# A change to a kernel

A Trainium2 kernel in raw Bass. Each change is traced through the code before it is run; then its result is given, and at the end why.

## The inputs

From the reference program:

~~~python
D_MODEL = 1024
BATCH = 1
SEQ = 256
DEPTH = 2
DEC_BATCH = 8
DEC_SEQ = 1
PAST_LEN = 2048
PAGE_SIZE = 128
N_RET_LAYERS = (DEPTH + 1) // 2
N_HG_LAYERS = DEPTH // 2
RET_HEADS = 4
RET_DK = D_MODEL // RET_HEADS
RET_DV = 2 * D_MODEL // RET_HEADS
RET_QK = RET_HEADS * RET_DK
RET_V = RET_HEADS * RET_DV
HG_EXPAND = 128
HG_HEADS = D_MODEL // HG_EXPAND
HG_DK = HG_EXPAND
HG_DV = D_MODEL // HG_HEADS
HG_W = HG_HEADS * HG_DK
D_FF = 2816
N_EXPERTS = 8
TOP_K = 2
D_FF_EXPERT = 3584
CHUNK = 64
ROPE_THETA = 10000.0
NORM_EPS = 1e-6
GN_EPS = 1e-5
kernel_name = "retnet_hgrn2_hybrid_moe_step"
F32 = jnp.float32
_drawn_inputs = setup_inputs
def setup_inputs(seed: int = 0) -> dict:
    key = jax.random.key(seed)
    ks = jax.random.split(key, 24)
    nrm = lambda k, shape, s: jax.random.normal(k, shape, F32) * s
    d = D_MODEL
    return {
        "x_prompt": nrm(ks[0], (BATCH, SEQ, d), 1.0),
        "x_sample": nrm(ks[1], (DEC_BATCH, DEC_SEQ, d), 1.0),
        "state_retention": nrm(ks[2], (N_RET_LAYERS, DEC_BATCH, RET_HEADS, RET_DK, RET_DV), 0.1),
        "state_hgrn": nrm(ks[3], (N_HG_LAYERS, DEC_BATCH, HG_HEADS, HG_DK, HG_DV), 0.5),
        "norm_mix_g": 1.0 + nrm(ks[4], (DEPTH, d), 0.02),
        "norm_ffn_g": 1.0 + nrm(ks[5], (DEPTH, d), 0.02),
        "final_norm_g": 1.0 + nrm(ks[6], (d,), 0.02),
        "ret_w_in": nrm(ks[7], (N_RET_LAYERS, d, 2 * RET_QK + 2 * RET_V), d ** -0.5),
        "ret_gn_g": 1.0 + nrm(ks[8], (N_RET_LAYERS, RET_V), 0.02),
        "ret_w_out": nrm(ks[9], (N_RET_LAYERS, RET_V, d), RET_V ** -0.5),
        "hg_w_in": nrm(ks[10], (N_HG_LAYERS, d, 4 * HG_W), d ** -0.5),
        "hg_lb_param": 1.0 + nrm(ks[11], (DEPTH, HG_W), 0.1),
        "hg_norm_g": 1.0 + nrm(ks[12], (N_HG_LAYERS, HG_HEADS * HG_DV), 0.02),
        "hg_w_out": nrm(ks[13], (N_HG_LAYERS, HG_HEADS * HG_DV, d), (HG_HEADS * HG_DV) ** -0.5),
        "ffn_w_gate": nrm(ks[14], (N_RET_LAYERS, d, D_FF), d ** -0.5),
        "ffn_w_up": nrm(ks[15], (N_RET_LAYERS, d, D_FF), d ** -0.5),
        "ffn_w_down": nrm(ks[16], (N_RET_LAYERS, D_FF, d), D_FF ** -0.5),
        "moe_router": nrm(ks[17], (N_HG_LAYERS, d, N_EXPERTS), d ** -0.5),
        "moe_w_gate": nrm(ks[18], (N_HG_LAYERS, N_EXPERTS, d, D_FF_EXPERT), d ** -0.5),
        "moe_w_up": nrm(ks[19], (N_HG_LAYERS, N_EXPERTS, d, D_FF_EXPERT), d ** -0.5),
        "moe_w_down": nrm(ks[20], (N_HG_LAYERS, N_EXPERTS, D_FF_EXPERT, d), D_FF_EXPERT ** -0.5),
    }
def setup_inputs(seed=0):
    import zlib
    import numpy as np
    out = dict(_drawn_inputs(seed))
    spreads = {}
    factors = {}
    for name, (base, spread) in spreads.items():
        noise = np.random.default_rng([zlib.crc32(name.encode()), seed]).standard_normal(out[name].shape)
        drawn = base * np.exp(spread * noise) if base else spread * noise
        out[name] = __import__('jax').numpy.asarray(drawn.astype(out[name].dtype))
    for name, factor in factors.items():
        out[name] = (out[name] * factor).astype(out[name].dtype)
    return out
~~~

## The kernel

This version passes the check below. Parts that the changes do not touch are left out, as marked.

~~~python
from contextlib import ExitStack
import numpy as np
import concourse.bass as bass
from concourse import mybir
ALU = mybir.AluOpType
ACT = mybir.ActivationFunctionType
F32 = mybir.dt.float32
F32R = mybir.dt.float32r
I32 = mybir.dt.int32
U32 = mybir.dt.uint32
AX = mybir.AxisListType
P = 128
D = 1024
KD = D // P
NP_ = 256
NS = 8
NT = NP_ + NS
PAST = 2048
RH, RDK, RDV = 4, 256, 512
HH = 8
FF = 2816
FT = FF // P
NE, FE = 8, 3584
C = 96
ROUNDS = -(-NT // C)
CHUNK = 64
NEPS, GEPS = 1e-6, 1e-5
PIECE = 4096
RING = 7
DRING = 5
FPL = 4
UNITS = 4
EXPERT = (("g", 0, 0), ("g", 0, 1), ("u", 0, 0), ("u", 0, 1), ("g", 1, 0), ("g", 1, 1), ("u", 1, 0), ("u", 1, 1),
          ("d", 0, 0), ("d", 0, 1), ("g", 2, 0), ("g", 2, 1), ("u", 2, 0), ("u", 2, 1), ("d", 1, 0), ("d", 1, 1),
          ("g", 3, 0), ("u", 3, 0), ("d", 2, 0), ("d", 2, 1), ("d", 3, 0))
EP = len(EXPERT)
HALF = PIECE // 2
NHALF = 2 * EP
HSLOTS = 3
AHEAD = 2
CONST = {}
_at = 0
for _n, _w in (("ident", P), ("mean_d", P), ("eps", 2),
               ("cos", NT), ("sin", NT), ("dmask", RH * 256), ("dout", 2 * RH), ("mean_gn", P), ("ones", P), ("col_gn", 64), ("col_hg", 64), ("rowsel", 8 * P),
               ("ltri", P), ("slot", C), ("exp8", 8), ("valid", 3), ("reset", NP_), ("lvl", 7 * P)):
    CONST[_n] = (_at, _at + _w)
    _at += _w
NCONST = _at
FIRST = CONST["cos"][0]
def constants():
    c = np.zeros((P, NCONST), np.float32)
    def put(name, v):
        a, b = CONST[name]
        c[:v.shape[0], a:b] = v.reshape(v.shape[0], -1)
    f = np.float32
    half = RDK // 2
    inv = np.power(f(10000.0), -np.arange(half, dtype=f) / f(half)).astype(f)
    pos = np.concatenate([np.arange(NP_), PAST + np.zeros(NS)]).astype(f)
    ang = (pos[None, :] * inv[:, None]).astype(f)
    put("cos", np.cos(ang))
    put("sin", np.sin(ang))
    lg = np.log1p(-np.exp2(-5.0 - np.arange(RH)))
    s, t = np.arange(P)[:, None], np.arange(P)[None, :]
    scale = RDK ** -0.5
    dm = np.zeros((P, RH, 2, P))
# ... lines 66 to 73 left out
    put("dout", do.astype(f))
    put("ident", np.eye(P, dtype=f))
    put("mean_d", np.full((P, P), 1.0 / D, f))
    put("mean_gn", np.full((P, P), 1.0 / RDV, f))
    put("ones", np.ones((P, P), f))
    put("col_gn", np.broadcast_to(np.eye(8) / RDV, (P, 8, 8)).astype(f))
    put("col_hg", np.broadcast_to(np.eye(8) / P, (P, 8, 8)).astype(f))
    put("rowsel", np.broadcast_to(np.eye(8)[:, :, None], (8, 8, P)).astype(f))
    put("ltri", (s < t).astype(f))
    put("slot", np.broadcast_to(np.arange(C), (P, C)).astype(f))
    put("exp8", np.broadcast_to(np.arange(8), (P, 8)).astype(f))
    va = np.ones((P, 3), f)
# ... lines 86 to 89 left out
    for l in range(7):
        m = 1 << l
        lv[:, l] = (s // (2 * m) == t // (2 * m)) & (s % (2 * m) < m) & (t % (2 * m) >= m)
    put("lvl", lv)
    put("eps", np.broadcast_to(np.array([NEPS, GEPS]), (P, 2)).astype(f))
    return c
GAMMA = [float(np.float32(1.0 - 2.0 ** (-5 - h))) for h in range(RH)]
VEC = {"mix": 0, "ffn": 16, "gn": 32, "hgn": 48, "lb": 56}
NVEC = 72
RWI_ORDER = (0, 2, 4, 5, 1, 3, 6, 7, 8, 9, 10, 11)
QK_TILES = [[2 * h, 2 * h + 1, 8 + 2 * h, 9 + 2 * h] for h in range(RH)]
UNIT_START, UNIT_LAG = 9, 2
def units_after(tile):
    return [u for u in range(NS * RH) if UNIT_START + u * 11 // 10 == tile]
def fills():
    order = []
    add = order.append
# ... lines 107 to 112 left out
    def tile(kind, i):
        nonlocal n
        add(((kind, i), n % 4))
        n += 1
    m = 0
    def ret_tile(kind, i):
        nonlocal m
        add(((kind, i), m % 3))
        m += 1
# ... lines 122 to 182 left out
    for j in range(12):
        add((("tok", j), j % 6))
    add((("lg", 0), 6))
    add((("rk", 0), 7))
    count = [0] * 8
    out = {}
# ... lines 189 to 193 left out
def hybrid_step(nc, ins, outs):
    FILL, BANKS = fills()
    with ExitStack() as ctx:
        def sb(name, shape, dt=F32, scope=ctx):
            return scope.enter_context(nc.sbuf_tensor(name, shape, dt))
        def sem(name):
            return ctx.enter_context(nc.semaphore(name))
        cst = sb("cst", [P, NCONST])
        vec = sb("vec", [P, NVEC])
        lbt = sb("lbt", [P, 8, 8])
# ... lines 204 to 221 left out
        hide_parts = sb("hide_parts", [P, 2 * 8 * C], F32R)
        earena = sb("expert_arena", [P, 9776])
        ps = ctx.enter_context(nc.psum_tensor("ps", [P, 8, 512], F32))
        def piece(s):
            return ring[:, s * PIECE:(s + 1) * PIECE]
        def cc(name):
            a, b = CONST[name]
            return cst[:, a:b]
        ident, ones = cc("ident"), cc("ones")
        cos, sin = cc("cos"), cc("sin")
        dmask = cc("dmask").rearrange("p (h t) -> p h t", h=RH)
        dout = cc("dout").rearrange("p (s h) -> p s h", s=2)
        col_gn = cc("col_gn").rearrange("p (h m) -> p h m", h=8)
        col_hg = cc("col_hg").rearrange("p (h m) -> p h m", h=8)
        rowsel = cc("rowsel").rearrange("p (h m) -> p h m", h=8)
        lvl = cc("lvl").bitcast(I32).rearrange("p (l m) -> p l m", l=7)
        eps_n, eps_g = cc("eps")[:, 0:1], cc("eps")[:, 1:2]
        def part(tensor, a, *shape):
            n = int(np.prod(shape))
            v = tensor[:, a:a + n]
            if len(shape) == 2:
                return v.rearrange("p (a b) -> p a b", a=shape[0])
            if len(shape) == 3:
                return v.rearrange("p (a b c) -> p a b c", a=shape[0], b=shape[1])
            return v
# ... lines 247 to 291 left out
        fsmp = part(small, 64, 8, 8)
        tots = part(small, 128, 4, 8)
        x_tok = part(earena, 0, 3, D)
        h_tok = part(earena, 3072, 3, D)
        gsel = part(earena, 6144, 3, C)
        act_g = part(earena, 6432, D)
        hide = part(earena, 7456, D)
        frees_at = 9264
        gfin = cst[:, CONST["dmask"][0]:CONST["dmask"][1]]
        y_out = cst[:, CONST["rowsel"][0]:CONST["rowsel"][1]]
        xe_hi = part(xe_parts, 0, 8, C)
        xe_lo = part(xe_parts, 8 * C, 8, C)
        hide_hi = part(hide_parts, 0, 8, C)
        hide_lo = part(hide_parts, 8 * C, 8, C)
        RB = frees_at
        w_rt = part(earena, RB, 8, 8)
        lg = part(earena, RB + 64, 3, 8)
        prb = part(earena, RB + 88, 3, 8)
        m8 = part(earena, RB + 112, 3, 8)
        ix = earena[:, RB + 136:RB + 160].bitcast(U32).rearrange("p (a b) -> p a b", a=3)
        ixf = part(earena, RB + 160, 3, 8)
        oa = part(earena, RB + 184, 3, 8)
        ob = part(earena, RB + 208, 3, 8)
        mm_ = part(earena, RB + 232, 3, 8)
        rk = part(earena, RB + 256, 4, 8)
        r1 = part(earena, RB + 288, 3, 8)
        reff = part(earena, RB + 312, 3, ROUNDS * 8 + 8)
        wab = part(earena, RB + 440, 3, 4)
        va = part(earena, RB + 452, 2, 3)
        vt = part(earena, RB + 458, 2, 3)
        rowf = part(earena, RB + 464, 2, 3)
        rowi = earena[:, RB + 470:RB + 476].bitcast(U32).rearrange("p (a b) -> p a b", a=2)
        nrf = part(earena, RB + 476, 4)
        nri = earena[:, RB + 480:RB + 481].bitcast(I32)
        red3 = part(earena, RB + 484, 3)
        fsum = part(earena, RB + 488, 3)
        frs = part(earena, RB + 492, 3)
        ya = part(ring, 0, 3, D)
        yb = part(ring, 3072, 3, D)
        yf = part(ring, 6144, 3, D)
        ysq = part(ring, 9216, D)
        v_scr = nc.dram_tensor("v_scr", (NS, 2048), F32)
        i_scr = nc.dram_tensor("i_scr", (NS, D), F32)
        y_scr = nc.dram_tensor("y_scr", ((ROUNDS * NE + 1) * C, D), F32)
        s_x = sem("tokens_loaded")
        s_c = sem("constants_loaded")
        s_c2 = sem("further_constants_loaded")
        s_v = sem("vectors_loaded")
        bank_full = [sem(f"bank_full{b}") for b in range(8)]
        bank_free = [sem(f"bank_free{b}") for b in range(8)]
        arrived = [sem(f"piece_arrived{s}") for s in range(DRING)]
        moe_arrived = [sem(f"expert_piece_arrived{s}") for s in range(RING)]
        lb_in = sem("bound_shifted")
# ... lines 345 to 382 left out
        hu_new = sem("hunit_updated")
        hu_pe = sem("hunit_multiplied")
        hu_out = [sem(f"hunit_stored{j}") for j in range(2)]
        rt_in = sem("router_loaded")
        e_ok = sem("softmax_exp")
        mask_ok = sem("choice_ready")
        route_ok = sem("rounds_ready")
        rows_ok = sem("output_rows_ready")
        sel_ok = sem("selection_ready")
        xg_full = sem("gathered")
        xe_hi_ok = sem("expert_x_high")
        xe_ok = sem("expert_x_low")
        gate_ok = sem("expert_silu_ready")
        hide_ok = sem("expert_hidden_ready")
        t_full = sem("expert_hidden_turned")
        hide_hi_ok = sem("expert_hidden_high")
        hide_lo_ok = sem("expert_hidden_low")
        w_hi_ok = sem("expert_weights_high_ready")
        w_lo_ok = sem("expert_weights_low_ready")
# ... lines 402 to 412 left out
        def bank(name, parts=P):
            return ps[0:parts, FILL[name][0], :]
        def filled(eng, name):
            b, k = FILL[name]
            eng.wait_ge(bank_full[b], k + 1)
        def frees(ins, name):
            ins.then_inc(bank_free[FILL[name][0]], 1)
        def freed(eng, name):
            b, k = FILL[name]
            eng.wait_ge(bank_free[b], k + 1)
# ... lines 423 to 440 left out
        HG_ORDER = (1, 2, 0, 3)
# ... lines 442 to 447 left out
        NDENSE = len(dense)
# ... lines 449 to 471 left out
        NB = len(blocks)
        def block_raw(n):
            _, p_, off, nk, col, k0, k1, _ = blocks[n]
            v = piece(where[p_])[:, off:off + nk * 256].rearrange("p (k n) -> p k n", k=nk)
            return v[:, k0:k1, col:col + P]
        def block_part(tensor, n):
            _, _, _, _, _, k0, k1, _ = blocks[n]
            return tensor[:, n % FPL, 0:P * (k1 - k0)].rearrange("p (k n) -> p k n", k=k1 - k0)
        def block_closes(n):
            kind, _ = blocks[n][0]
            return kind != "fd" or blocks[n][6] + blocks[n][7] == FT
        moe_g = ins["moe_w_gate"][0].rearrange("e (k p) n -> p e k n", p=P)
        moe_u = ins["moe_w_up"][0].rearrange("e (k p) n -> p e k n", p=P)
        def moe_source(e, kind, c, z):
            if kind == "d":
                rows = ins["moe_w_down"][0][bass.ds(e, 1), D * c:min(D * c + D, FE), :]
                return rows.rearrange("e (p j) n -> p e (j n)", p=P)[:, :, PIECE * z:PIECE * z + PIECE]
            w = moe_g if kind == "g" else moe_u
            if c < 3:
                return w[:, bass.ds(e, 1), 4 * z:4 * z + 4, D * c:D * c + D]
            return w[:, bass.ds(e, 1), :, 3 * D:FE]
        def moe_dest(kind, c, t):
            v = piece(t % RING)
            if kind == "d":
                return v.rearrange("p (e n) -> p e n", e=1)
            return v.rearrange("p (e k n) -> p e k n", e=1, k=4 if c < 3 else 8)
        def half_raw(g):
            a = (g // 2 % RING) * PIECE + (g % 2) * HALF
            return ring[:, a:a + HALF]
        def half_lo(g):
            a = (g % 2) * HALF
            return ring_lo[g // 2 % RING][:, a:a + HALF]
        def half_hi(g):
            a = (g % HSLOTS) * HALF
            return w_hi_mem[:, a:a + HALF]
        def last_half(kind, c):
            return 2 * max(t for t, (k, c_, _) in enumerate(EXPERT) if (k, c_) == (kind, c)) + 1
        AFTER_G = {last_half("g", c) + AHEAD: c for c in range(4)}
        AFTER_U = {last_half("u", c) + AHEAD: c for c in range(4)}
        AFTER_T = {last_half("g", c + 1) + AHEAD: c for c in range(3)}
        AFTER_T3 = last_half("d", 2) - 2 + AHEAD
        AFTER_XB = last_half("d", 2) + AHEAD
        T_BANKS = 7
        def turned(c, z):
            return 2 * c + z + 1
        def bank_t(z):
            return ps[:, 6 + z, 0:4 * C].rearrange("p (a s) -> p a s", a=4)
        ret_in = ins["state_retention"][0].rearrange("b h (k p) e -> b h p k e", p=P)
        ret_out = outs["ret_s"][0].rearrange("b h (k p) e -> b h p k e", p=P)
        ret_pout = outs["ret_p"][0, 0].rearrange("h (k p) e -> h p k e", p=P)
        hg_in = ins["state_hgrn"][0].rearrange("b h d e -> b d h e")
        hg_out = outs["hg_s"][0].rearrange("b h d e -> b d h e")
        hg_pout = outs["hg_p"][0, 0].rearrange("h d e -> d h e")
        block = ctx.enter_context(nc.Block())
        V_STORES = (16, 48, 64, 96)
        def unit_of(u):
            return u % NS, u // NS
        @block.sync
        def _(sp):
            sp.wait_ge(s_x, 32)
            sp.wait_ge(s_c, 16)
            for n, (name, loads) in enumerate(dense):
                if n >= DRING:
                    filled(sp, last_tile[dense[n - DRING][0]])
                for src, k, w, off in loads:
                    dst = piece(n % DRING)[:, off:off + k * w].rearrange("p (k n) -> p k n", k=k)
                    sp.dma_start(dst, src).then_inc(arrived[n % DRING], 16)
                if n == 0:
                    sp.dma_start(cst[:, FIRST:], ins["consts"][:, FIRST:]).then_inc(s_c2, 16)
            def reused(e, t):
                prev = t - RING
                if prev < 0:
                    e, prev = e - 1, prev + EP
                sp.wait_ge(w_used, e * NHALF + (2 * prev + 2 + HSLOTS))
            def load_piece(e, t):
                kind, c, z = EXPERT[t]
                sp.dma_start(moe_dest(kind, c, t), moe_source(e, kind, c, z)).then_inc(moe_arrived[t % RING], 16)
            for t in range(EP):
                if t < DRING:
                    filled(sp, last_tile[dense[NDENSE - DRING + t][0]])
                elif t < RING:
                    filled(sp, ("hrs", 7))
                    sp.wait_ge(hs_store, 16)
                    freed(sp, ("kt", 3))
                    for j in range(2):
                        sp.wait_ge(hu_out[j], 16 * (NS // 2))
                else:
                    reused(0, t)
                load_piece(0, t)
            def expert(e, i):
                for t in range(EP):
                    reused(i, t)
                    load_piece(e, t)
            with sp.Fori(1, NE) as e:
                expert(e, e)
            sp.wait_ge(route_ok, 1)
            rounds = sp.value_load(nri[0:1, 0:1], min_val=1, max_val=ROUNDS)
            with sp.If(rounds > 1):
                with sp.Fori(1, rounds) as r:
                    with sp.Fori(0, NE) as e:
                        expert(e, r * NE + e)
        @block.gpsimd
        def _(pool):
            def load_state(u):
                b, h = unit_of(u)
                j = u % UNITS
                if u >= UNITS:
                    w = u - UNITS
                    pool.wait_ge(unit_pe, w + 1)
                    pool.wait_ge(unit_out[j], 16 * (u // UNITS))
                pool.dma_start(unit[:, j, 0:1024].rearrange("p (k e) -> p k e", k=2), ret_in[b, h])\
                    .then_inc(unit_s[j], 16)
# ... lines 584 to 605 left out
                        .then_inc(unit_out[w % UNITS], 16)
            filled(pool, ("so", 0))
            for h in range(UNITS):
                pool.wait_ge(unit_out[h], 16 * NS)
            pool.wait_ge(s_store[0], 32)
            pool.wait_ge(s_store[1], 32)
            filled(pool, ("fd", 7))
            nc.gpsimd.memset(hunit[1][:, 1, :], 0.0).then_inc(zero_ok, 1)
            pool.wait_ge(zero_ok, 1)
            nz = (ROUNDS - 1) * NE * C // P
            pool.dma_start(y_scr[(NE + 1) * C:, :].rearrange("(t p) d -> p t d", p=P),
                           hunit[1][:, 1:2, :].to_broadcast([P, nz, D])).then_inc(zero_stored, 16)
            def load_h(b):
                if b >= 2:
                    pool.wait_ge(hu_pe, b - 1)
                    pool.wait_ge(hu_out[b % 2], 16 * (b // 2))
                pool.dma_start(hunit[b % 2][:, 0, :].rearrange("p (h e) -> p h e", h=8), hg_in[b])\
                    .then_inc(hu_in[b % 2], 16)
            load_h(0)
            load_h(1)
# ... lines 626 to 631 left out
            def link(i):
                steps[0] += 1
                i.then_inc(pool_step, 1)
                pool.wait_ge(pool_step, steps[0])
            def load_i(b):
                pool.dma_start(hunit[b % 2][:, 1, :], i_scr[b, :].partition_broadcast(P)).then_inc(hu_i[b % 2], 16)
# ... lines 638 to 640 left out
            G = nc.gpsimd
            for b in range(NS):
                S = hunit[b % 2][:, 0, :].rearrange("p (h e) -> p h e", h=8)
                I = hunit[b % 2][:, 1, :].rearrange("p (h e) -> p h e", h=8)
# ... lines 645 to 647 left out
                link(G.tensor_tensor(I, I, hk[:, :, NP_ + b:NP_ + b + 1].to_broadcast([P, 8, P]), ALU.mult))
                if 1 <= b < NS - 1:
                    load_h(b + 1)
                G.tensor_tensor(S, S, I, ALU.add).then_inc(hu_new, 1)
                pool.wait_ge(hu_new, b + 1)
                pool.dma_start(hg_out[b], hunit[b % 2][:, 0, :].rearrange("p (h e) -> p h e", h=8))\
                    .then_inc(hu_out[b % 2], 16)
                if b + 2 < NS:
                    load_i(b + 2)
            pool.wait_ge(all_stored, 1)
            pool.wait_ge(rows_ok, 1)
            for t in range(3):
                m = P if t < 2 else NS
                for w, dst in enumerate((ya, yb)):
                    pool.indirect_dma_start(dst[0:m, t, :], None, y_scr[:, :],
                                            bass.IndirectOffsetOnAxis(ap=rowi[0:m, w, t:t + 1], axis=0))\
                        .then_inc(ya_in[t], 16)
        @block.scalar
        def _(act):
            A = nc.scalar
            steps = [0]
            def link(i):
                steps[0] += 1
                i.then_inc(act_step, 1)
                act.wait_ge(act_step, steps[0])
            act.dma_start(x_in[:, 0:2, :], ins["x_prompt"][0].rearrange("(t p) d -> p t d", p=P)).then_inc(s_x, 16)
            act.dma_start(x_in[0:NS, 2, :], ins["x_sample"].rearrange("b s d -> (b s) d")).then_inc(s_x, 16)
            act.dma_start(cst[:, 0:FIRST], ins["consts"][:, 0:FIRST]).then_inc(s_c, 16)
            for src, r, n in ((ins["norm_mix_g"].rearrange("l (k p) -> (l k) p", p=P), VEC["mix"], 16),
                              (ins["norm_ffn_g"].rearrange("l (k p) -> (l k) p", p=P), VEC["ffn"], 16),
# ... lines 678 to 681 left out
            def norm(n):
                for hf_ in range(2):
                    if n:
                        freed(act, (("wo", "fd", "hw")[n - 1], 4 * hf_ + 3))
                        filled(act, (("wo", "fd", "hw")[n - 1], 7))
                    else:
                        for j in range(5):
                            freed(act, ("xt", j))
                    A.activation(hT[:, 4 * hf_:4 * hf_ + 4, :], xT[:, 4 * hf_:4 * hf_ + 4, :], ACT.Square)\
                        .then_inc(squares, 1)
                filled(act, ("ms", n))
                frees(A.activation(std[:, :], bank(("ms", n))[:, 0:NT], ACT.Sqrt, bias=eps_n), ("ms", n))
# ... lines 694 to 739 left out
            def high_part(n):
                act.wait_ge(arrived[where[blocks[n][1]]], need[blocks[n][1]])
                if n >= FPL:
                    if block_closes(n - FPL):
                        filled(act, blocks[n - FPL][0])
                    else:
                        act.wait_ge(fw_used, sum(not block_closes(m) for m in range(n - FPL + 1)))
                A.copy(block_part(fw_hi, n), block_raw(n)).then_inc(fw_hi_ok, 1)
# ... lines 748 to 830 left out
            def high(i, g):
                t = g // 2
                if g % 2 == 0:
                    act.wait_ge(moe_arrived[t % RING], i * (16 * (EP // RING)) + 16 * (t // RING + 1))
                act.wait_ge(w_used, i * NHALF + (g + 1))
                A.copy(half_hi(g), half_raw(g)).then_inc(w_hi_ok, 1)
            def x_high(i, z):
                act.wait_ge(xg_full, i * 2 + (z + 1))
                A.copy(xe_hi[:, 4 * z:4 * z + 4, :], bank_t(1 - z)).then_inc(xe_hi_ok, 1)
            def hidden_high(i, c, z):
                act.wait_ge(t_full, i * T_BANKS + turned(c, z))
                A.copy(hide_hi[:, 4 * z:4 * z + 4, :], bank_t(z)).then_inc(hide_hi_ok, 1)
            for z in range(2):
                x_high(0, z)
            def store_y(i):
                act.wait_ge(w_used, i * NHALF + HSLOTS)
                act.wait_ge(y_store, i * 16 + 16)
                A.copy(y_out[0:C, :], ps[0:C, 4:6, :].rearrange("p a n -> p (a n)")).then_inc(y_free, 1)
                act.wait_ge(y_free, i + 1)
                act.dma_start(y_scr[bass.ds(i * C, C), :], y_out[0:C, :]).then_inc(y_store, 16)
            with act.Fori(0, rounds) as r:
                with act.Fori(0, NE) as e:
# ... lines 853 to 872 left out
            store_y(rounds * NE)
            act.wait_ge(y_store, rounds * (16 * NE) + 32)
            A.copy(frs[:, 0:1], red3[:, 0:1]).then_inc(all_stored, 1)
            for t in range(3):
# ... lines 877 to 895 left out
        def _(dve):
            V = nc.vector
            steps = [0]
            def link(i):
                steps[0] += 1
                i.then_inc(dve_step, 1)
                dve.wait_ge(dve_step, steps[0])
# ... lines 903 to 926 left out
            def norm(n, gain):
                freed(dve, ("ms", n))
                link(V.reciprocal(rstd[:, :], std[:, :]))
                filled(dve, ("ms", n))
                for k in range(KD):
                    V.scalar_tensor_tensor(out=hT[:, k, :], in0=xT[:, k, :], scalar=vec[:, gain + k:gain + k + 1],
                                           in1=rstd[:, :], op0=ALU.mult, op1=ALU.mult).then_inc(h_ready, 1)
            def residual(kind):
                for i in range(8):
                    filled(dve, (kind, i))
                    frees(V.tensor_tensor(xT[:, i, :], xT[:, i, :], bank((kind, i))[:, 0:NT], ALU.add), (kind, i))
                freed(dve, (kind, 7))
# ... lines 939 to 956 left out
            def v_rows(i):
                filled(dve, ("vtr", i))
                s = bank(("vtr", i))
                V.tensor_copy(v_tok[:, :, P * i:P * i + P], s[:, 0:256].rearrange("p (a e) -> p a e", a=2))
                if i >= 8 and i % 4 == 0:
                    dve.wait_ge(v_stored, V_STORES[i // 4 - 2])
                parts_ = v_smp[i // 4 % 2]
                rows, o = parts_[(i % 4) * len(parts_) // 4]
                e = P * (i % 4) - o
                frees(V.tensor_copy(rows[:, e:e + P], s[0:NS, 256:384]), ("vtr", i))
            def update(u):
                b, h = unit_of(u)
                j = u % UNITS
                S = unit[:, j, 0:1024]
                dve.wait_ge(unit_s[j], 16 * (u // UNITS + 1))
                link(V.tensor_scalar(S, S, GAMMA[h], None, ALU.mult))
                dve.wait_ge(unit_v[j], 16 * (u // UNITS + 1))
                for k in range(2):
                    i = V.scalar_tensor_tensor(out=S[:, 512 * k:512 * k + 512], in0=unit[:, j, 1024:1536],
                                               scalar=ksmp[:, 2 * h + k, b:b + 1], in1=S[:, 512 * k:512 * k + 512],
                                               op0=ALU.mult, op1=ALU.add)
                i.then_inc(unit_new, 1)
# ... lines 979 to 1026 left out
            def low_part(n):
                dve.wait_ge(fw_hi_ok, n + 1)
                V.tensor_tensor(block_part(fw_lo, n), block_raw(n), block_part(fw_hi, n).bitcast(F32), ALU.subtract)\
                    .then_inc(fw_lo_ok, 1)
# ... lines 1031 to 1074 left out
            T = [bch[:, :, c, CHUNK - 1] for c in range(4)]
# ... lines 1076 to 1078 left out
            def reader(l):
                return ("lv", l + 1, 3) if l <= 6 else ("cr", 1)
            def exponents(l):
                if l >= 2:
                    filled(dve, reader(l - 2))
                L = lev[l % 2]
# ... lines 1085 to 1109 left out
            def operands(l):
                dve.wait_ge(lev_exp, l + 1)
                L = lev[l % 2]
# ... lines 1113 to 1119 left out
                else:
                    L = L.rearrange("p (h t) -> p h t", h=8)
                    i = V.tensor_tensor(L, L, hk[:, :, 0:NP_], ALU.mult)
                i.then_inc(lev_x, 1)
            def choose(l):
                if l:
                    freed(dve, ("lv", l - 1, 3))
                for j in range(4):
                    filled(dve, ("lv", l, j))
                    src = bank(("lv", l, j)).rearrange("p (a t) -> p a t", a=4)
                    dst = att[:, 2 * j:2 * j + 2, :, :].rearrange("p h a t -> p (h a) t")
                    if l == 0:
                        i = V.tensor_tensor(dst, src, ident.unsqueeze(1).to_broadcast([P, 4, P]), ALU.mult)
                    else:
                        i = V.copy_predicated(dst, lvl[:, l - 1, :].unsqueeze(1).to_broadcast([P, 4, P]), src)
                    frees(i, ("lv", l, j))
            for h in range(UNITS):
# ... lines 1137 to 1171 left out
            norm(3, VEC["ffn"] + 8)
            V.memset(h_tok[:, 2, :], 0.0).then_inc(pad_ok, 1)
            link(V.memset(lg, 0.0))
            filled(dve, ("lg", 0))
# ... lines 1176 to 1190 left out
            link(V.tensor_copy(ixf, ix))
            valid = cc("valid")
            for t in range(3):
                V.tensor_scalar(oa[:, t, :], cc("exp8"), ixf[:, t, 0:1], valid[:, t:t + 1], ALU.is_equal, ALU.mult)
                i = V.tensor_scalar(ob[:, t, :], cc("exp8"), ixf[:, t, 1:2], valid[:, t:t + 1], ALU.is_equal, ALU.mult)
            link(i)
            V.tensor_tensor(mm_, oa, ob, ALU.add).then_inc(mask_ok, 1)
            link(V.tensor_tensor(wab[:, :, 2], m8[:, :, 0], m8[:, :, 1], ALU.add))
            link(V.reciprocal(wab[:, :, 3], wab[:, :, 2]))
            V.tensor_tensor(wab[:, :, 0], m8[:, :, 0], wab[:, :, 3], ALU.mult)
            V.tensor_tensor(wab[:, :, 1], m8[:, :, 1], wab[:, :, 3], ALU.mult)
            filled(dve, ("rk", 0))
            frees(V.tensor_copy(rk, bank(("rk", 0))[:, 0:32].rearrange("p (a e) -> p a e", a=4)), ("rk", 0))
            freed(dve, ("rk", 0))
            def select(i):
                for t in range(3):
                    s = V.tensor_scalar(gsel[:, t, :], cc("slot"), reff[:, t, bass.ds(i, 1)], None, ALU.is_equal)
                s.then_inc(sel_ok, 1)
            dve.wait_ge(mask_ok, 1)
            link(V.memset(reff, -1.0))
            for r in range(ROUNDS):
                link(V.tensor_scalar(r1, rk[:, 0:3, :], 1.0 - r * C, None, ALU.add))
                link(V.tensor_tensor(r1, r1, mm_, ALU.mult))
                link(V.tensor_scalar(reff[:, :, 8 * r:8 * r + 8], r1, -1.0, None, ALU.add))
            link(V.reduce_max(nrf[:, 0:1], rk[:, 3, :], AX.X))
            link(V.memset(nrf[:, 1:2], 1.0))
            for r in range(1, ROUNDS):
                link(V.tensor_scalar(nrf[:, 2:3], nrf[:, 0:1], float(r * C), None, ALU.is_gt))
                link(V.tensor_tensor(nrf[:, 1:2], nrf[:, 1:2], nrf[:, 2:3], ALU.add))
            V.tensor_copy(nri, nrf[:, 1:2]).then_inc(route_ok, 1)
            dve.sem_inc(hide_ok, 1)
            select(0)
            for w, o in enumerate((oa, ob)):
                link(V.tensor_tensor(r1, rk[:, 0:3, :], o, ALU.mult))
                link(V.reduce_sum(va[:, w, :], r1, AX.X))
                link(V.tensor_scalar(rowf[:, w, :], ixf[:, :, w], float(C), float(C), ALU.mult, ALU.add))
                link(V.tensor_tensor(rowf[:, w, :], rowf[:, w, :], va[:, w, :], ALU.add))
                for r in range(1, ROUNDS):
                    link(V.tensor_scalar(vt[:, w, :], va[:, w, :], float(r * C), float((NE - 1) * C), ALU.is_ge,
                                         ALU.mult))
                    link(V.tensor_tensor(rowf[:, w, :], rowf[:, w, :], vt[:, w, :], ALU.add))
            V.tensor_copy(rowi, rowf).then_inc(rows_ok, 1)
            dve.wait_ge(route_ok, 1)
            rounds = dve.value_load(nri[0:1, 0:1], min_val=1, max_val=ROUNDS)
            def x_low(i, z):
                dve.wait_ge(xe_hi_ok, i * 2 + (z + 1))
                V.tensor_tensor(xe_lo[:, 4 * z:4 * z + 4, :], bank_t(1 - z), xe_hi[:, 4 * z:4 * z + 4, :].bitcast(F32),
                                ALU.subtract).then_inc(xe_ok, 1)
            def hidden_low(i, c, z):
                dve.wait_ge(hide_hi_ok, i * T_BANKS + turned(c, z))
                V.tensor_tensor(hide_lo[:, 4 * z:4 * z + 4, :], bank_t(z),
                                hide_hi[:, 4 * z:4 * z + 4, :].bitcast(F32), ALU.subtract).then_inc(hide_lo_ok, 1)
            for z in range(2):
                x_low(0, z)
            with dve.Fori(0, rounds) as r:
                with dve.Fori(0, NE) as e:
                    i = r * NE + e
                    select(i + 1)
                    for g in range(NHALF):
                        dve.wait_ge(w_hi_ok, i * NHALF + (g + 1))
                        V.tensor_tensor(half_lo(g), half_raw(g), half_hi(g).bitcast(F32), ALU.subtract)\
                            .then_inc(w_lo_ok, 1)
                        if g in AFTER_U:
                            c = AFTER_U[g]
                            w = D if c < 3 else 512
                            dve.wait_ge(gate_ok, i * 4 + (c + 1))
                            dve.wait_ge(w_used, i * NHALF + (last_half("u", c) + 1 + HSLOTS))
                            V.tensor_tensor(hide[0:C, 0:w], act_g[0:C, 0:w],
                                            ps[0:C, 2:4, :].rearrange("p a n -> p (a n)")[:, 0:w], ALU.mult)\
                                .then_inc(hide_ok, 1)
                        if g in AFTER_T:
# ... lines 1262 to 1268 left out
            for t in range(4):
# ... lines 1270 to 1276 left out
                if t:
# ... lines 1278 to 1281 left out
                    V.scalar_tensor_tensor(out=yf[0:m, z, :], in0=yf[0:m, z, :], scalar=frs[0:m, z:z + 1],
                                           in1=gfin[0:m, :], op0=ALU.mult, op1=ALU.mult).then_inc(fin_ok, 1)
        @block.tensor
        def _(pe):
            def claim(name):
                b, k = FILL[name]
                if k:
                    pe.wait_ge(bank_free[b], k)
            def close(ins, name):
                ins.then_inc(bank_full[FILL[name][0]], 1)
            def mm(out, lhsT, rhs, first=True, last=True):
                return nc.tensor.matmul(out, lhsT, rhs, start=first, stop=last)
            pe.wait_ge(s_c, 16)
            pe.wait_ge(s_x, 32)
            for j in range(4):
                claim(("xt", j))
                for a in range(4):
                    k = 4 * (j % 2) + a
                    i = nc.tensor.transpose(bank(("xt", j))[:, P * a:P * a + P], x_in[:, j // 2, P * k:P * k + P], ident)
                close(i, ("xt", j))
            for k in range(KD):
                i = nc.tensor.transpose(bank(("xt", 4))[:, NS * k:NS * k + NS], x_in[0:NS, 2, P * k:P * k + P],
                                        ident[0:NS, 0:NS])
            close(i, ("xt", 4))
            pe.wait_ge(s_v, 80)
            close(nc.tensor.transpose(bank(("xt", 5))[:, 0:NVEC], vrow[0:NVEC, :], ident[0:NVEC, 0:NVEC]), ("xt", 5))
            def mean_square(n):
                claim(("ms", n))
                for k in range(KD):
                    if k % 4 == 0:
                        pe.wait_ge(squares, 2 * n + k // 4 + 1)
                    i = mm(bank(("ms", n))[:, 0:NT], cc("mean_d"), hT[:, k, :], k == 0, k == KD - 1)
                close(i, ("ms", n))
            def arrive(name):
                pe.wait_ge(arrived[where[name]], need[name])
            def project(name, w, n_norm=None):
                claim(name)
                for k in range(KD):
                    if n_norm is not None:
                        pe.wait_ge(h_ready, 8 * n_norm + k + 1)
                    i = mm(bank(name)[:, 0:NT], w[:, k, :], hT[:, k, :], k == 0, k == KD - 1)
                close(i, name)
            def pview(name, k, off=0, n=None):
                w = (n or PIECE // k) * k
                return piece(where[name])[:, off:off + w].rearrange("p (k n) -> p k n", k=k)
            def to_tokens(kind, src, dst):
                freed(pe, src)
                claim(dst)
                o = bank(dst)
                for a in range(2):
                    nc.tensor.transpose(o[:, P * a:P * a + P], kind[:, P * a:P * a + P], ident)
                close(nc.tensor.transpose(o[0:NS, 256:384], kind[:, NP_:NT], ident), dst)
            mean_square(0)
            def attention(h):
# ... lines 1336 to 1343 left out
                for st in range(2):
                    for k in range(2):
                        i = nc.tensor.transpose(bank(("kdt", h))[:, 256 * st + P * k:256 * st + P * k + P],
                                                kT[:, 2 * h + k, P * st:P * st + P], ident)
                close(i, ("kdt", h))
                freed(pe, ("sc", h))
# ... lines 1350 to 1378 left out
            def sample_units(tile_):
                for u in units_after(tile_ - UNIT_LAG):
                    sample_unit(u)
# ... lines 1382 to 1467 left out
            for a, kind in enumerate(("hf", "hi", "hq")):
                for i in range(8):
                    p_ = ("hwi", 2 * a + i // 4)
                    if i % 4 == 0:
                        arrive(p_)
                    project((kind, i), pview(p_, 8)[:, :, P * (i % 4):P * (i % 4) + P], 2 if a + i == 0 else None)
                    if kind == "hi" and i:
                        to_tokens(itmp[:, (i - 1) % 2, :], ("hi", i - 1), ("itr", i - 1))
# ... lines 1476 to 1480 left out
            for l in range(8):
                if l:
                    pe.wait_ge(lev_x, l)
                for j in range(4):
                    name = ("lv", l, j)
                    claim(name)
                    for a in range(4):
                        h, t = 2 * j + a // 2, a % 2
                        if l:
                            L = lev[(l - 1) % 2].rearrange("p (h t) -> p h t", h=8)
# ... lines 1491 to 1508 left out
            L = lev[1].rearrange("p (h t) -> p h t", h=8)
# ... lines 1510 to 1516 left out
            L = lev[0].rearrange("p (n t) -> p n t", t=P)
            for j in range(4):
                claim(("kt", j))
                for a in range(4):
                    i = nc.tensor.transpose(bank(("kt", j))[:, P * a:P * a + P], L[:, 4 * j + a, :], ident)
                close(i, ("kt", j))
            freed(pe, ("itr", 7))
# ... lines 1524 to 1568 left out
            for j in range(12):
                src, t, q = (xT, j // 2, j % 2) if j < 6 else (hT, (j - 6) // 2, j % 2)
                m = P if t < 2 else NS
                claim(("tok", j))
                for a in range(4):
                    i = nc.tensor.transpose(bank(("tok", j))[0:m, P * a:P * a + P], src[:, 4 * q + a, P * t:P * t + m],
                                            ident)
                close(i, ("tok", j))
            pe.wait_ge(rt_in, 32)
            claim(("lg", 0))
# ... lines 1579 to 1583 left out
            pe.wait_ge(mask_ok, 1)
            claim(("rk", 0))
            for t in range(4):
                for s in range(min(t + 1, 3)):
                    i = mm(bank(("rk", 0))[:, 8 * t:8 * t + 8], cc("ltri") if s == t else ones, mm_[:, s, :],
                           s == 0, s == min(t, 2))
            close(i, ("rk", 0))
            for j in range(6, 12):
                freed(pe, ("tok", j))
            freed(pe, ("rk", 0))
            pe.wait_ge(route_ok, 1)
            rounds = pe.value_load(nri[0:1, 0:1], min_val=1, max_val=ROUNDS)
            pe.sem_inc(w_used, HSLOTS)
            def gather(i, z):
                if z == 0:
                    pe.wait_ge(sel_ok, i + 1)
                for k in range(4 * z, 4 * z + 4):
                    for t in range(3):
                        j = mm(ps[:, 7 - z, C * (k % 4):C * (k % 4) + C], h_tok[:, t, P * k:P * k + P], gsel[:, t, :],
                               t == 0, t == 2)
                j.then_inc(xg_full, 1)
            for z in range(2):
                gather(0, z)
            with pe.Fori(0, rounds) as r:
                with pe.Fori(0, NE) as e:
                    n = r * NE + e
                    def turn(c, z):
                        pe.wait_ge(hide_ok, n * 4 + (c + 2))
                        w = 8 if c < 3 else 4
                        columns = hide[0:C, 0:P * w].rearrange("s (p j) -> s j p", j=w)
                        for a in range(4):
                            j = nc.tensor.transpose(ps[:, 6 + z, C * a:C * a + C], columns[:, 4 * z + a, :],
                                                    ident[0:C, 0:C])
                        j.then_inc(t_full, 1)
                    def multiply(g):
                        kind, c, z = EXPERT[g // 2]
                        if kind == "d":
                            rows = [(4 * z + 2 * (g % 2) + a, a, q) for a in range(2) for q in range(2)]
                            outs_ = [ps[0:C, 4 + q, :] for _, _, q in rows]
                            x_hi, x_lo = hide_hi, hide_lo
                            first, last = c == 0 and z == 0 and g % 2 == 0, c == 3 and g % 2 == 1
                        elif c < 3:
                            rows = [(4 * z + 2 * (g % 2) + a, a, q) for a in range(2) for q in range(2)]
                            outs_ = [ps[0:C, (0 if kind == "g" else 2) + q, :] for _, _, q in rows]
                            x_hi, x_lo = xe_hi, xe_lo
                            first, last = z == 0 and g % 2 == 0, z == 1 and g % 2 == 1
                        else:
                            rows = [(4 * (g % 2) + a, a // 2, a % 2) for a in range(4)]
                            outs_ = [ps[0:C, 0 if kind == "g" else 2, :] for _ in rows]
                            x_hi, x_lo = xe_hi, xe_lo
                            first, last = g % 2 == 0, g % 2 == 1
# ... lines 1635 to 1646 left out
                    for g in range(NHALF):
# ... lines 1648 to 1652 left out
                                pe.wait_ge(y_free, n + 1)
                            pe.wait_ge(hide_lo_ok, n * T_BANKS + min(2 * c + 2, T_BANKS))
                        i = multiply(g)
                        i.then_inc(w_used, 1)
                        if g in (last_half("g", 1), last_half("g", 2), last_half("g", 3)):
                            for z in range(2):
                                turn(c - 1, z)
                        if g == last_half("d", 2) - 2:
                            turn(3, 0)
                            gather(n + 1, 0)
                        if g == last_half("d", 2):
                            pe.wait_ge(hide_lo_ok, n * T_BANKS + T_BANKS)
                            gather(n + 1, 1)
INPUTS = ["x_prompt", "x_sample", "state_retention", "state_hgrn", "norm_mix_g", "norm_ffn_g", "final_norm_g",
          "ret_w_in", "ret_gn_g", "ret_w_out", "hg_w_in", "hg_lb_param", "hg_norm_g", "hg_w_out", "ffn_w_gate",
          "ffn_w_up", "ffn_w_down", "moe_router", "moe_w_gate", "moe_w_up", "moe_w_down"]
OUTPUTS = [("y_p", (1, NP_, D)), ("y_s", (NS, 1, D)), ("ret_p", (1, 1, RH, RDK, RDV)),
           ("ret_s", (1, NS, RH, RDK, RDV)), ("hg_p", (1, 1, HH, P, P)), ("hg_s", (1, NS, HH, P, P))]
def kernel(**inputs):
    import concourse.bacc as bacc
    from concourse.bass_utils import run_bass_kernel_spmd
    nc = bacc.Bacc("TRN2", target_bir_lowering=False, num_devices=1)
    arrays = {name: np.ascontiguousarray(inputs[name]) for name in INPUTS}
    arrays["consts"] = constants()
    ins = {n: nc.dram_tensor("in_" + n, a.shape, mybir.dt.from_np(a.dtype), kind="ExternalInput").ap()
           for n, a in arrays.items()}
    outs = {n: nc.dram_tensor("out_" + n, s, F32, kind="ExternalOutput").ap() for n, s in OUTPUTS}
    hybrid_step(nc, ins, outs)
    r = run_bass_kernel_spmd(nc, [{"in_" + n: a for n, a in arrays.items()}], core_ids=[0])
    return tuple(r.results[0]["out_" + n] for n, _ in OUTPUTS)
~~~

## The check

Each version is built for the chip and then run in the instruction-level simulator with its race detector on. The run must end, and the outputs must be finite and agree with the reference within bounds. A version can fail by a data race, a semaphore race, a deadlock, NaN or inf, wrong values, a read of memory that it has not written, or a refusal by the build. The simulator fills memory that was never written with NaN and refuses most reads of bytes that still belong to an earlier tile.

## Change 1, to the kernel above

~~~diff
--- before.py
+++ after.py
@@ -298,6 +298,7 @@
         hide = part(earena, 7456, D)
         frees_at = 9264
         gfin = cst[:, CONST["dmask"][0]:CONST["dmask"][1]]
+        x_row = cst[:, CONST["lvl"][0] - 128:CONST["lvl"][1]]
         y_out = cst[:, CONST["rowsel"][0]:CONST["rowsel"][1]]
         xe_hi = part(xe_parts, 0, 8, C)
         xe_lo = part(xe_parts, 8 * C, 8, C)
@@ -315,7 +316,7 @@
         mm_ = part(earena, RB + 232, 3, 8)
         rk = part(earena, RB + 256, 4, 8)
         r1 = part(earena, RB + 288, 3, 8)
-        reff = part(earena, RB + 312, 3, ROUNDS * 8 + 8)
+        reff = part(earena, RB + 312, 3)
         wab = part(earena, RB + 440, 3, 4)
         va = part(earena, RB + 452, 2, 3)
         vt = part(earena, RB + 458, 2, 3)
@@ -332,6 +333,7 @@
         ysq = part(ring, 9216, D)
         v_scr = nc.dram_tensor("v_scr", (NS, 2048), F32)
         i_scr = nc.dram_tensor("i_scr", (NS, D), F32)
+        x_scr = nc.dram_tensor("x_scr", ((ROUNDS * NE + 2) * C, D), F32)
         y_scr = nc.dram_tensor("y_scr", ((ROUNDS * NE + 1) * C, D), F32)
         s_x = sem("tokens_loaded")
         s_c = sem("constants_loaded")
@@ -389,6 +391,8 @@
         route_ok = sem("rounds_ready")
         rows_ok = sem("output_rows_ready")
         sel_ok = sem("selection_ready")
+        x_scattered = sem("x_rows_scattered")
+        x_row_in = sem("expert_x_rows_in")
         xg_full = sem("gathered")
         xe_hi_ok = sem("expert_x_high")
         xe_ok = sem("expert_x_low")
@@ -512,6 +516,7 @@
         AFTER_T3 = last_half("d", 2) - 2 + AHEAD
         AFTER_XB = last_half("d", 2) + AHEAD
         T_BANKS = 7
+        X_AT = 9
         def turned(c, z):
             return 2 * c + z + 1
         def bank_t(z):
@@ -546,7 +551,12 @@
             def load_piece(e, t):
                 kind, c, z = EXPERT[t]
                 sp.dma_start(moe_dest(kind, c, t), moe_source(e, kind, c, z)).then_inc(moe_arrived[t % RING], 16)
+            def load_rows(i):
+                sp.dma_start(x_row[0:C, :], x_scr[bass.ds(i * C, C), :]).then_inc(x_row_in, 16)
             for t in range(EP):
+                if t == X_AT:
+                    sp.wait_ge(x_scattered, 96)
+                    load_rows(2)
                 if t < DRING:
                     filled(sp, last_tile[dense[NDENSE - DRING + t][0]])
                 elif t < RING:
@@ -560,6 +570,9 @@
                 load_piece(0, t)
             def expert(e, i):
                 for t in range(EP):
+                    if t == X_AT:
+                        sp.wait_ge(xg_full, i * 2 + 2)
+                        load_rows(i + 2)
                     reused(i, t)
                     load_piece(e, t)
             with sp.Fori(1, NE) as e:
@@ -654,8 +667,15 @@
                     .then_inc(hu_out[b % 2], 16)
                 if b + 2 < NS:
                     load_i(b + 2)
+            for j in range(6, 12):
+                freed(pool, ("tok", j))
+            pool.wait_ge(rows_ok, 1)
+            for t in range(3):
+                m = P if t < 2 else NS
+                for w in range(2):
+                    pool.indirect_dma_start(x_scr[:, :], bass.IndirectOffsetOnAxis(ap=rowi[0:m, w, t:t + 1], axis=0),
+                                            h_tok[0:m, t, :], None).then_inc(x_scattered, 16)
             pool.wait_ge(all_stored, 1)
-            pool.wait_ge(rows_ok, 1)
             for t in range(3):
                 m = P if t < 2 else NS
                 for w, dst in enumerate((ya, yb)):
@@ -1202,16 +1222,13 @@
             filled(dve, ("rk", 0))
             frees(V.tensor_copy(rk, bank(("rk", 0))[:, 0:32].rearrange("p (a e) -> p a e", a=4)), ("rk", 0))
             freed(dve, ("rk", 0))
-            def select(i):
-                for t in range(3):
-                    s = V.tensor_scalar(gsel[:, t, :], cc("slot"), reff[:, t, bass.ds(i, 1)], None, ALU.is_equal)
-                s.then_inc(sel_ok, 1)
             dve.wait_ge(mask_ok, 1)
-            link(V.memset(reff, -1.0))
-            for r in range(ROUNDS):
-                link(V.tensor_scalar(r1, rk[:, 0:3, :], 1.0 - r * C, None, ALU.add))
-                link(V.tensor_tensor(r1, r1, mm_, ALU.mult))
-                link(V.tensor_scalar(reff[:, :, 8 * r:8 * r + 8], r1, -1.0, None, ALU.add))
+            link(V.tensor_scalar(reff, rk[:, 0:3, 0], 1.0, None, ALU.add))
+            link(V.tensor_tensor(reff, reff, mm_[:, :, 0], ALU.mult))
+            link(V.tensor_scalar(reff, reff, -1.0, None, ALU.add))
+            for t in range(3):
+                j = V.tensor_scalar(gsel[:, t, :], cc("slot"), reff[:, t:t + 1], None, ALU.is_equal)
+            j.then_inc(sel_ok, 1)
             link(V.reduce_max(nrf[:, 0:1], rk[:, 3, :], AX.X))
             link(V.memset(nrf[:, 1:2], 1.0))
             for r in range(1, ROUNDS):
@@ -1219,7 +1236,6 @@
                 link(V.tensor_tensor(nrf[:, 1:2], nrf[:, 1:2], nrf[:, 2:3], ALU.add))
             V.tensor_copy(nri, nrf[:, 1:2]).then_inc(route_ok, 1)
             dve.sem_inc(hide_ok, 1)
-            select(0)
             for w, o in enumerate((oa, ob)):
                 link(V.tensor_tensor(r1, rk[:, 0:3, :], o, ALU.mult))
                 link(V.reduce_sum(va[:, w, :], r1, AX.X))
@@ -1245,7 +1261,6 @@
             with dve.Fori(0, rounds) as r:
                 with dve.Fori(0, NE) as e:
                     i = r * NE + e
-                    select(i + 1)
                     for g in range(NHALF):
                         dve.wait_ge(w_hi_ok, i * NHALF + (g + 1))
                         V.tensor_tensor(half_lo(g), half_raw(g), half_hi(g).bitcast(F32), ALU.subtract)\
@@ -1594,16 +1609,18 @@
             pe.wait_ge(route_ok, 1)
             rounds = pe.value_load(nri[0:1, 0:1], min_val=1, max_val=ROUNDS)
             pe.sem_inc(w_used, HSLOTS)
-            def gather(i, z):
-                if z == 0:
-                    pe.wait_ge(sel_ok, i + 1)
+            pe.wait_ge(sel_ok, 1)
+            for z in range(2):
                 for k in range(4 * z, 4 * z + 4):
                     for t in range(3):
                         j = mm(ps[:, 7 - z, C * (k % 4):C * (k % 4) + C], h_tok[:, t, P * k:P * k + P], gsel[:, t, :],
                                t == 0, t == 2)
                 j.then_inc(xg_full, 1)
-            for z in range(2):
-                gather(0, z)
+            def turn_rows(z):
+                for k in range(4 * z, 4 * z + 4):
+                    j = nc.tensor.transpose(ps[:, 7 - z, C * (k % 4):C * (k % 4) + C], x_row[0:C, P * k:P * k + P],
+                                            ident[0:C, 0:C])
+                j.then_inc(xg_full, 1)
             with pe.Fori(0, rounds) as r:
                 with pe.Fori(0, NE) as e:
                     n = r * NE + e
@@ -1659,10 +1676,11 @@
                                 turn(c - 1, z)
                         if g == last_half("d", 2) - 2:
                             turn(3, 0)
-                            gather(n + 1, 0)
+                            pe.wait_ge(x_row_in, n * 16 + 16)
+                            turn_rows(0)
                         if g == last_half("d", 2):
                             pe.wait_ge(hide_lo_ok, n * T_BANKS + T_BANKS)
-                            gather(n + 1, 1)
+                            turn_rows(1)
 INPUTS = ["x_prompt", "x_sample", "state_retention", "state_hgrn", "norm_mix_g", "norm_ffn_g", "final_norm_g",
           "ret_w_in", "ret_gn_g", "ret_w_out", "hg_w_in", "hg_lb_param", "hg_norm_g", "hg_w_out", "ffn_w_gate",
           "ffn_w_up", "ffn_w_down", "moe_router", "moe_w_gate", "moe_w_up", "moe_w_down"]
~~~

### Trace

1. Hunks, in order.
 - `x_row`: a new view of `cst`, columns `lvl`-128 to the end of `lvl`.
 - `reff`: shrinks to shape 3, at the same offset.
 - `x_scr`: a new DRAM tensor of `(ROUNDS*NE+2)*C` rows.
 - `x_scattered`, `x_row_in`: two new semaphores. `X_AT = 9`.
 - sync: `load_rows(2)` in the first piece loop, `load_rows(i+2)` in `expert`.
 - gpsimd: waits on `tok` 6 to 11 and on `rows_ok`, then six scatters of `h_tok` into `x_scr`.
 - vector: `select` goes; one selection for expert 0 remains in `gsel`, with one `sel_ok`.
 - tensor: `gather` runs once; `turn_rows` transposes `x_row` into banks 7 and 6 for later experts, `xg_full` as before.

2. The view. `lvl` is 7*128 = 896 columns, so `x_row` is 1024 wide, equal to D. The 128 columns before it are the second half of `reset` (256 wide); `valid` lies before `reset` and is untouched. `lvl` is read in `choose`, on the vector queue, long before `rows_ok`. The load into `x_row` waits for `x_scattered` 96, and the scatters wait for `rows_ok`, which a later vector instruction raises. The `lvl` part therefore closes on `V.tensor_copy(rowi, rowf).then_inc(rows_ok, 1)`. The printed lines do not show the readers of `reset`; that part stays unjudged.

3. The first expert's selection. `reff` is now `(rk[:, 0:3, 0] + 1) * mm_[:, :, 0] - 1`: rank for a token that chose expert 0, -1 otherwise. With r = 0 the old code had the same constant, `1.0 - r * C` = 1. `link` separates the three writes, as the Trainium skill's VectorE page requires for a same-engine read after write. `reff[:, t:t + 1]` is one scalar per partition. `gsel` gets zeros in slots with no token, so expert 0 sees zero rows in its empty slots. `sel_ok` reaches 1 and the tensor engine waits for 1. This agrees.

4. The scatter indices. `rowf` is `ixf*C + C + rank`, plus `(NE-1)*C` per extra round. For expert 0, rank 0, that is row 96; for expert 1, rank 0, row 192; for expert 7, rank 95, row 863. Block e+1 belongs to expert e in round 0. `load_rows(2)` reads rows 192 to 287, expert 1: correct. ROUNDS is ceil(264/96) = 3, so `x_scr` has 26 blocks; the last load has i = 23 and takes block 25, in range. The index pairs are unique within each DMA, because two tokens never share an expert and rank.

5. Are the scatter's sources ready? `freed(pool, ("tok", j))` for j = 6..11 covers the evacuation of those banks into `h_tok`, of which the copy itself is in omitted lines; `h_tok` is addressed as 128, 128 and 8 partitions, so the zero pad is not scattered. Six DMAs of 16 give 96, and the wait is for the full 96, so no partial count is used.

6. Semaphore counts for the single `x_row`. First load: `x_row_in` 16. Expert n = 0 waits for 16, turns both halves, and `xg_full` goes from 2 to 4. At i = 1 the sync queue waits for `xg_full` 1*2+2 = 4 and then overwrites `x_row`. `x_row_in` becomes 32, which n = 1 waits for. Middle, n = 4: wait 80; loads made by then are the first plus i = 1..4, five, 80. Last of round 0, n = 7: wait 128; eight loads, 128. The write after read closes on `sp.wait_ge(xg_full, i * 2 + 2)`.

7. Can this deadlock? At t = 9 the sync queue waits for the scatters, which need gpsimd past its `NS` loop and `rows_ok`. The vector engine reaches `rows_ok` without an expert piece. Pieces 7 and 8 need `w_used` from early products of expert 0, which use the one-off gather. Expert 0 asks for `x_row` only at `last_half("d", 2) - 2`. EXPERT has ("d", 2, 1) at index 19, so that is half 37, while the load is issued before piece 9. No cycle appears in the printed lines.

8. Banks. `turn_rows(0)` fills bank 7, `turn_rows(1)` bank 6, four blocks of 96 columns = 384 fp32, inside a bank. They stand where `gather(n + 1, z)` stood; the wait `hide_lo_ok, n * T_BANKS + T_BANKS` still precedes bank 6. For bank 7, its last hidden tile is turned(2, 1) = 6, and half 37 is a "d" half with c = 2, whose printed wait is for min(2*2+2, 7) = 6; its guarding condition is partly omitted. The transpose reads 96 partitions of `x_row` against `ident[0:C, 0:C]`: legal shape.

9. Who writes all bytes that `load_rows` reads? The DMA reads `x_scr[bass.ds(i * C, C), :]`, all 96 rows of a block. The only writers of `x_scr` are the six scatters. They write 2 * 264 = 528 rows in all. Blocks 2 to 8, experts 1 to 7, hold 7 * 96 = 672 rows. Even if every scattered row fell in them, 144 would remain unwritten. Is there a zero fill? The one printed memset with a DRAM broadcast goes to `y_scr[(NE + 1) * C:, :]`; nothing fills `x_scr`, whose name is new in this change and so cannot occur in omitted lines.

10. Block 9 makes it worse. `expert(e, 7)` issues `load_rows(9)`, rows 864 to 959, which belong to expert 0 of round 1. If no expert has more than 96 tokens, `rounds` is 1 and that whole block is unwritten, yet n = 7 turns it.

11. What follows the read. The unwritten rows hold the NaN fill and, should the load go through, land in `x_row`. `turn_rows` moves them through the tensor engine; the Trainium skill describes a transpose as a matmul in transpose mode against an identity. Whether NaN stays in its own slot or spreads through zero products is not settled here. In either case `x_high` and `x_low` would then find NaN in the banks that feed `xe_hi` and `xe_lo`. The old `gather` produced zeros for empty slots through `gsel`; that property was lost with it.

12. Weighing. Indices, counts, reuse of `x_row` and queue order hold on the printed lines. The certain fault is that `load_rows` takes full blocks of a DRAM scratch of which at least 144 rows in blocks 2 to 8 were never written, on every schedule and every routing. It is met at one of the row loads, before any arithmetic on the data. The forecast is a failure by a read of unwritten memory; the NaN this yields in the expert inputs is the neighbouring description, should the simulator let the DMA copy it first.

Verdict before the run: it reads memory that it has not written, or goes out of bounds (chance of passing: 4 in 100).

### Result

The version produced NaN or inf.

~~~text
NonfiniteError: x_scr has 28672 nan elements, 29.166666666666668%
~~~

## Trying a fix

Step 9 found it. The message's 28672 elements are 28 rows of `D` = 1024; 29.17% is their share of 96 rows, one `load_rows` block. Scatters leave empty slots unfilled, so blocks 2 to 25 need zeros first, including the block 9 of step 10.

~~~diff
--- before.py
+++ after.py
@@ -393,4 +393,5 @@
         sel_ok = sem("selection_ready")
         x_scattered = sem("x_rows_scattered")
+        x_zeroed = sem("x_rows_zeroed")
         x_row_in = sem("expert_x_rows_in")
         xg_full = sem("gathered")
@@ -626,4 +627,8 @@
             nc.gpsimd.memset(hunit[1][:, 1, :], 0.0).then_inc(zero_ok, 1)
             pool.wait_ge(zero_ok, 1)
+            nx = ROUNDS * NE * C // P
+            pool.dma_start(x_scr[2 * C:, :].rearrange("(t p) d -> p t d", p=P),
+                           hunit[1][:, 1:2, :].to_broadcast([P, nx, D])).then_inc(x_zeroed, 16)
+            pool.wait_ge(x_zeroed, 16)
             nz = (ROUNDS - 1) * NE * C // P
             pool.dma_start(y_scr[(NE + 1) * C:, :].rearrange("(t p) d -> p t d", p=P),
~~~

Rows 192 to 2495 are 2304 = 18 * 128, so the fill covers exactly blocks 2 to 25. Its wait precedes the scatters and every reload of `hunit[1]`, and its own semaphore leaves the counts of `zero_stored` alone. Empty slots then hold zero, as under the old gather. The remaining risks are a race report among the six scatters, and an omitted reader of `reset` beneath `x_row`; both look small against the closed fault. Chance of passing: 84 in 100.

The patched version passed the check.

The run confirms that the loads lacked a fill of the rows that the scatters leave out. The patch fills blocks 2 to 25; blocks 10 to 25 are loaded only when `rounds` is above 1, and the messages do not show whether this run reached them. The patched version was not run on a chip. It cures the fault and keeps the change whole. It gives up the overlap of this fill with the `y_scr` fill and `load_h`. `pool.wait_ge(x_zeroed, 16)` could also stand after the `y_scr` fill, as long as it precedes the first write to the zero source `hunit[1][:, 1, :]`.

## Why change 1 failed

Every row of a scratch buffer that a block load reads must have been written before the load, and a scatter by index writes only the rows it names. The rule comes from the code and the check's NaN fill. Before the change the removed `gather` protected these lines: `gsel` was zero in an empty slot, so its product was zero; and no unwritten byte was read, because `gather` read only `h_tok` and `gsel`, both written in full.

On a chip the empty rows would hold whatever DRAM held. `rowi` names only real tokens' rows, so finite leftovers look harmless; leftover NaN could spread if the transpose multiplies by zeros, which was not settled here. Not run.

The trace in hindsight. The forecast of a failure and its cause were right; its class was not, since the verdict named a read of unwritten memory and the run is reported as NaN, which step 12 held only as the neighbouring description. Steps 9 and 10 decided the case and hold. The result settles the order that step 12 left open: the checker objects to `x_scr` itself, the source of the load; step 11's further path through `xe_hi` and `xe_lo` was not shown. Steps 2 (readers of `reset`), 5 (the copies into `h_tok`) and 8 (a partly omitted condition) rested on left-out lines; the patched version keeps the lines they judged and passed, which settles them for the simulator only.

To carry over. When a selection that yields zeros for empty slots is replaced by a scatter to DRAM and a fixed-size block load, count the rows written against the rows read and look for a zero fill of the difference.
